# A change to a kernel

A Trainium2 kernel in raw Bass. Each change is traced through the code before it is run; then its result is given, and at the end why.

## The inputs

From the reference program:

~~~python
D_MODEL = 1024
BATCH = 1
SEQ = 512
DEPTH = 2
GRID_W = 64
CTX_LEN = 256
HEAD_DIM = 64
ATTN_HEADS = 8
KV_HEADS = 2
Q_PER_KV = ATTN_HEADS // KV_HEADS
ATTN_WIDTH = ATTN_HEADS * HEAD_DIM
KV_WIDTH = KV_HEADS * HEAD_DIM
WINDOW = 128
BLOCK = 128
FOURIER_GROUPS = 4
FOURIER_GROUP_DIM = 64
FOURIER_WIDTH = FOURIER_GROUPS * FOURIER_GROUP_DIM
CONV_GROUPS = 4
CONV_WIDTH = 256
CONV_TAPS = 3
MIX_WIDTH = ATTN_WIDTH + FOURIER_WIDTH + CONV_WIDTH
PROJ_SIZES = (ATTN_WIDTH, KV_WIDTH, KV_WIDTH, ATTN_WIDTH,
              FOURIER_WIDTH, FOURIER_WIDTH,
              CONV_WIDTH, CONV_WIDTH, CONV_WIDTH, CONV_WIDTH)
PROJ_WIDTH = 2 * ATTN_WIDTH + 2 * KV_WIDTH + 2 * FOURIER_WIDTH + 4 * CONV_WIDTH
ROPE_FREQS = HEAD_DIM // 4
ROPE_BASE = 10000.0
NORM_EPS = 1e-6
A_HEADS = 6
A_PAIRS = ((128, 1), (512, 4), (2048, 16))
B_HEADS = 4
B_QK_DIM = 32
B_V_DIM = 2 * B_QK_DIM
C_HEADS = 6
C_Q_LORA = 256
C_KV_LORA = 128
C_NOPE = 64
C_ROPE = 32
C_V = 64
ROPE_THETA = 10000.0
def setup_inputs(seed=0):
    out = dict(first_inputs(seed))
    for name, value in second_inputs(seed + 1).items():
        if name != "x":
            out[name + "_2"] = value
    return out
def setup_inputs(seed=0):
    import zlib
    import numpy as np
    out = dict(_drawn_inputs(seed))
    spreads = {}
    factors = {'b_mod': 2.918,
     'sink': 8.0,
     'conv_b': 8.0,
     'q_norm_g_2': 8.0,
     'kv_norm_g_2': 8.0,
     'diff_lambda_2': 7.142,
     'subln_g_2': 6.466}
    for name, (base, spread) in spreads.items():
        noise = np.random.default_rng([zlib.crc32(name.encode()), seed]).standard_normal(out[name].shape)
        drawn = base * np.exp(spread * noise) if base else spread * noise
        out[name] = __import__('jax').numpy.asarray(drawn.astype(out[name].dtype))
    for name, factor in factors.items():
        out[name] = (out[name] * factor).astype(out[name].dtype)
    return out
~~~

## The kernel

This version passes the check below. Parts that the changes do not touch are left out, as marked.

~~~python
from contextlib import ExitStack
import numpy as np
import concourse.bass as bass
from concourse import mybir
F32 = mybir.dt.float32
F32R = mybir.dt.float32r
ALU = mybir.AluOpType
ACT = mybir.ActivationFunctionType
AX_X = mybir.AxisListType.X
P = 128
D = 1024
KD = D // P
SEQ, CTX, DEPTH = 512, 256, 2
XT, CT = SEQ // P, CTX // P
TOK = SEQ + CTX
NT = XT + CT
# ... lines 17 to 26 left out
RAW, SPLIT = 3, 2
UP_SLOT = 1
TILE = 2048
PIECE = 512
# ... lines 31 to 35 left out
        self.sem = ctx.enter_context(nc.semaphore(name))
        self.seen = seen.setdefault(name, {})
        self.count = 0
    def nth(self, key, by=1):
        self.count += by
        self.seen[key] = self.count
        return by
    def name_latest(self, key):
        self.seen[key] = self.count
    def at(self, key):
        return self.seen.get(key, 1)
    def after(self, key):
        return self.sem, self.at(key)
def _constants():
# ... lines 50 to 59 left out
    def rotation(n, half):
        r = np.zeros((n, n), f)
        for i in range(n):
            first = (i % (2 * half)) < half
# ... lines 64 to 103 left out
def _program(nc, I, out, seen):
    ctx = ExitStack()
    with ctx:
        base = -(-nc.sbuf_base // 64) * 64
        names = {}
        def at(name, shape, off, dt=F32):
            n = 4 * int(np.prod(shape[1:]))
            assert base + off + n <= nc.sbuf_usable_end, (name, off, n)
            names[name] = (off, n)
            return nc.alloc_sbuf_tensor_at(name, shape, dt, offset=base + off)
# ... lines 114 to 133 left out
        rstd = put("rstd", [P, 16])
# ... lines 135 to 141 left out
        res = put("res", [P, XT, D])
        res_c_at = off
        res_c = put("res_c", [P, CT, D])
# ... lines 145 to 168 left out
        xn = at("xn", [P, NT, D], mix_at)
        first_hi = [at(f"first_hi{i}", [P, TILE], names["h_hi"][0] + 4 * TILE * i, F32R) for i in range(3)]
        first_lo = [at(f"first_lo{i}", [P, TILE], names["h_lo"][0] + 4 * TILE * i, F32R) for i in range(3)]
# ... lines 172 to 264 left out
        s_hi = Signal(nc, ctx, seen, "hi")
# ... lines 266 to 278 left out
        s_lo = Signal(nc, ctx, seen, "lo")
# ... lines 280 to 310 left out
        s_first_lo = Signal(nc, ctx, seen, "first_lo")
# ... lines 312 to 320 left out
        s_tile_hi = Signal(nc, ctx, seen, "tile_hi")
        s_tile_lo = Signal(nc, ctx, seen, "tile_lo")
# ... lines 323 to 330 left out
        s_vectors = Signal(nc, ctx, seen, "vectors")
# ... lines 332 to 336 left out
        s_x_landed = [Signal(nc, ctx, seen, f"x_landed{i}") for i in range(3)]
        s_xn = Signal(nc, ctx, seen, "xn")
# ... lines 339 to 343 left out
        def mod_tile(l, j):
            return ((l, "mod", j), [(lambda r: r.rearrange("p (k c) -> p k c", k=KD),
                                     cols(I["w_mod"][l], 256 * j, 256 * j + 256))], True)
        def mix_tiles(l):
            t = []
            def proj(what, parts):
                t.append(((l, *what), [(lambda r, o=o, n=n: r.rearrange("p (k c) -> p k c", k=KD)[:, :, o:o + n],
                                        cols(I["w_in"][l], a, a + n)) for o, a, n in parts], True))
# ... lines 352 to 358 left out
            for part in ("cos", "sin"):
                t.append(((l, "dft", part), [(lambda r: r.rearrange("p (k c) -> p k c", k=XT),
                                              I[f"dft_{part}{SEQ}"].rearrange("(k p) c -> p k c", p=P))], True))
            if l < DEPTH - 1:
                t.append(((l, "dft", "ctx"), [
                    (lambda r, i=i: r[:, 512 * i:512 * i + 512].rearrange("p (k c) -> p k c", k=CT),
                     I[f"dft_{part}{CTX}"].rearrange("(k p) c -> p k c", p=P))
# ... lines 366 to 373 left out
        def second_tiles(l):
            y = DEPTH + l
            t = []
            for what, *cut in SECOND:
                if what == "up":
                    up = []
                    for k in range(2):
                        w = I["w_uq_2"][l][P * k:P * k + P, :].rearrange("p (h c) -> p h c", h=C_HEADS)
# ... lines 382 to 384 left out
                    w = I["w_ukv_2"][l].rearrange("p (h c) -> p h c", h=C_HEADS)
# ... lines 386 to 389 left out
                elif what in ("c", "av"):
                    j, a, n = cut
                    t.append(((y, what, j), [(lambda r, n=n: r[:, 0:4 * n].rearrange("p (k c) -> p k c", k=4),
                                              I["w_in_2"][l][512 * j:512 * j + 512, a:a + n].rearrange("(k p) c -> p k c", p=P))], True))
                else:
                    j, a, n = cut
                    t.append(((y, what, j), [(lambda r, n=n: r[:, 0:KD * n].rearrange("p (k c) -> p k c", k=KD),
                                              cols(I["w_in_2"][l], a, a + n))], True))
            for ch in range(2):
                w = I["w_o_2"][l][:, 512 * ch:512 * ch + 512].rearrange("(k p) c -> p k c", p=P)
# ... lines 400 to 402 left out
            for j in range(FC):
                t.append(((y, "ff", j), [
                    (lambda r, i=i: r.rearrange("p (k c) -> p k c", k=KD)[:, :, P * i:P * i + P],
                     cols(I[w][l], P * j, P * j + P)) for i, w in enumerate(("w_gate_2", "w_up_2"))], True))
            for j in range(FC // 2):
                t.append(((y, "down", j), [(lambda r: r.rearrange("p (k c) -> p k c", k=2),
                                         I["w_down_2"][l][256 * j:256 * j + 256, :].rearrange("(k p) c -> p k c", p=P))], True))
            return t
        stream = []
        mods_in_attention = {0: [(0, j) for j in range(8, 12)] + [(1, j) for j in range(8)],
                             1: [(1, j) for j in range(8, 12)]}
        FIRST = [(0, "mod", j) for j in (0, 4, 1, 5, 2, 6, 3, 7)]
        for l in range(DEPTH):
            outs = [((l, "out", ch, kh), [square(I["w_out"][l], ch, kh)], True) for ch, kh in ((0, 1), (0, 0), (1, 0), (1, 1))]
# ... lines 417 to 423 stand in the diff
        place = {what: n for n, (what, _, _) in enumerate(stream)}
        splits = [what for what, _, is_split in stream if is_split and what not in FIRST]
        split_at = {what: i for i, what in enumerate(splits)}
        assert all(split_at[(DEPTH + l, "up")] % SPLIT == UP_SLOT for l in range(DEPTH))
# ... lines 428 to 435 stand in the diff
            return {"c": 4 * 416, "av": 4 * 384}.get(what[1], 2 * CT * CTX if what[1:] == ("dft", "ctx") else TILE)
        landed, counts = [], [0] * RAW
        for n, (_, loads, _) in enumerate(stream):
            counts[n % RAW] += 16 * len(loads)
            landed.append(counts[n % RAW])
        landed_sems = [ctx.enter_context(nc.semaphore(f"tile_landed{r}")) for r in range(RAW)]
        def raw_of(what):
            return raw[:, place[what] % RAW, :]
        def wait_landed(eng, what):
            n = place[what]
            eng.wait_ge(landed_sems[n % RAW], landed[n])
        consts = [(rot[:], I["rot"]),
                  (cos1[:], I["cos1"]), (sin1[:], I["sin1"]),
                  (band_mid[:], I["band_mid"]), (band_first[:], I["band_first"]),
                  (sinks[:], I["sink"].rearrange("l h -> (l h)").partition_broadcast(P)),
                  (table[0:BUCKETS, :], I["rel_bias_2"]), (table[BUCKETS:, :], I["pick"]), (hot[:], I["hot"])]
        vectors = [(ident[:], I["ident"]), (fold[:], I["fold"]),
                   (vec[0:8, :], I["c"].rearrange("a (r p) -> (a r) p", p=P)),
                   (vec[8:16, :], I["c_ctx"].rearrange("(r p) -> r p", p=P))]
        VB = []
        for l in range(DEPTH):
            b0 = 16 + 48 * l
            VB.append(dict(b_mod=b0, g_pre=b0 + 24, g_post=b0 + 32, conv_w=b0 + 40, conv_b=b0 + 46))
            vectors += [(vec[b0:b0 + 24, :], I["b_mod"][l].rearrange("(r p) -> r p", p=P)),
                       (vec[b0 + 24:b0 + 32, :], I["g_pre"][l].rearrange("(r p) -> r p", p=P)),
                       (vec[b0 + 32:b0 + 40, :], I["g_post"][l].rearrange("(r p) -> r p", p=P)),
                       (vec[b0 + 40:b0 + 46, :], I["conv_w"][l].rearrange("t (r p) -> (t r) p", p=P)),
                       (vec[b0 + 46:b0 + 48, :], I["conv_b"][l].rearrange("(r p) -> r p", p=P))]
        LG = 16 + 48 * DEPTH
        vectors += [(vec[LG:LG + 4, :], I["q_norm_g_2"].rearrange("l (r p) -> (l r) p", p=P)), (vec[LG + 4:LG + 6, :], I["kv_norm_g_2"])]
        NV = LG + 6
        def units1(l):
            u = []
            for h in range(HEADS):
                b = HD * (h // 4)
                for i in range(XT + (CT if l < DEPTH - 1 else 0)):
                    vs = [v1[:, XT + j, b:b + HD] for j in range(CT)]
                    keys = [(0, SEQ, CTX)]
                    if i < XT:
                        lo, hi = max(0, i - 1), min(XT - 1, i + 1)
                        vs += [v1[:, j, b:b + HD] for j in range(lo, hi + 1)]
                        keys.append((CTX, P * lo, P * (hi - lo + 1)))
# ... lines 478 to 490 left out
        def units2():
            def unit(kind, h, i, q, k, v, mask, at_col):
                n = P * (i + 1)
                return dict(kind=kind, head=h, i=i, n=n, q=q[:, P * i:P * i + P], k=k[:, 0:n], vs=[v[:, j, HD * h:HD * h + HD] for j in range(i + 1)],
                            mask=mask[:, 384 - P * i:SEQ], col=at_col + HD * h, second=False, first=False)
            pairs, others = [], []
            for h in range(B_HEADS):
                for i in SLOT_ORDER:
                    two = [unit("b", h, i, bq[:, 2 * h + m, :], bk[:, 2 * h + m, :], vb, strip(A_HEADS + h), 384) for m in range(2)]
                    two[0]["first"], two[1]["second"] = True, True
# ... lines 501 to 514 left out
            for i, x in enumerate(u):
                x["rank"] = None
                if not x["first"]:
# ... lines 518 to 560 left out
        MOD_STEP = (4, 6)
        def tx(l, k):
            return k % 4 if l == 0 else k
        def slots(y):
            return sc, pt, 1024, (2, 1, 1, 4)
# ... lines 566 to 579 stand in the diff
                        sp.dma_start(dst, src).then_inc(s_consts.sem, 16)
                    for dst, src in ((dft_ccos[:], I["dft_ccos"]), (dft_csin[:], I["dft_csin"])):
                        sp.dma_start(dst, src).then_inc(s_wf_landed.sem, 16)
                    sp.wait_ge(s_wf_zero.sem, s_wf_zero.at(0))
                    for l in range(DEPTH):
                        for h in range(2):
                            sp.dma_start(wf[HD * h:HD * h + HD, l, :, HD * h:HD * h + HD],
                                         I["w_fourier"][l].rearrange("(c h) a b -> h a c b", h=2)[h]).then_inc(s_wf_landed.sem, 16)
                if what == (0, "bc"):
                    sp.wait_ge(s_bias_row.sem, 16)
                    for h in range(A_HEADS + B_HEADS):
                        sp.dma_start(scratch[h].rearrange("(p n) -> p n", n=SEQ + P),
                                     row[h:h + 1, :].broadcast_to((P, SEQ + P))).then_inc(s_bias_rows.sem, 16)
                if what == (1, "q", 1):
                    sp.wait_ge(s_scores.sem, s_scores.at((0, len(units1(0)) - 1)))
                    for dst, src in ((cos1[:], I["cos1"]), (sin1[:], I["sin1"])):
# ... lines 596 to 601 stand in the diff
            sp.wait_ge(s_stored.sem, 16 * XT)
# ... lines 603 to 615 stand in the diff
                if a % HALF == 0:
                    pool.wait_ge(s_tile_hi.sem, s_tile_hi.at((what, a // HALF)))
                pool.tensor_tensor(w_lo[:, i % SPLIT, a:e], raw_of(what)[:, a:e], w_hi[:, i % SPLIT, a:e].bitcast(F32),
                                   ALU.subtract).then_inc(s_tile_lo.sem, s_tile_lo.nth((what, p)))
                s_tile_lo.name_latest(what)
            def ctx_lo(l, k):
# ... lines 622 to 641 stand in the diff
            pool.memset(wf[:], 0.0).then_inc(s_wf_zero.sem, s_wf_zero.nth(0))
            for i, what in enumerate(splits):
                if i == 0:
                    continue
                if what == (1, "q", 0):
                    for t in range(NT - 1):
                        x_ = res[:, t, :] if t < XT else res_c[:, t - XT, :]
                        pool.wait_ge(s_y_gated.sem, s_y_gated.at((0, t)))
                        pool.tensor_tensor(x_, x_, y1[:, t, :], ALU.add).then_inc(s_x_final.sem, s_x_final.nth((0, t)))
                if what == (1, "kv"):
                    for k in range(KD):
                        ctx_lo(1, k)
                if what[1:] == ("o", 0, 0):
                    R = slice(HD, QC)
                    pool.wait_ge(s_kr_parts.sem, s_kr_parts.at(what[0]))
                    pool.wait_ge(s_tile_lo.sem, s_tile_lo.at(splits[i - 1]))
# ... lines 658 to 662 left out
                for p in range(-(-width(what) // PIECE)):
                    tile_lo_part(i, p)
        @block.scalar
        def _(act):
            todo = list(splits)
            def split_next(halves=(0, 1)):
                if not todo:
                    return
                what = todo[0]
                i = split_at[what]
                for n in halves:
                    if n == 0:
                        if i >= SPLIT:
                            act.wait_ge(s_mm.sem, s_mm.at(("tile", splits[i - SPLIT])))
                        wait_landed(act, what)
                    a, b = HALF * n, min(HALF * n + HALF, width(what))
                    if a < b:
                        act.activation(w_hi[:, i % SPLIT, a:b], raw_of(what)[:, a:b], ACT.Copy).then_inc(s_tile_hi.sem, s_tile_hi.nth((what, n)))
                    if n == 1:
                        s_tile_hi.name_latest(what)
                        todo.pop(0)
            def root(key, a, n):
                act.wait_ge(s_var.sem, s_var.at(key))
                act.activation(rstd[:, a:a + n], ssq[:, a:a + n], ACT.Sqrt).then_inc(s_root.sem, s_root.nth(key))
            def squares(l, t):
                src = res[:, t, :] if t < XT else res_c[:, t - XT, :]
                act.activation(xn[:, t, :], src, ACT.Square, accum_out=ssq[:, 8 + t:9 + t]).then_inc(s_ssq.sem, s_ssq.nth((l, "pre", t)))
# ... lines 690 to 704 left out
            def exp_units(y, units, at_step):
                s_, t_, width, (n_s, n_t, n_o, n_b) = slots(y)
                for step in range(len(units) + n_b - 1):
# ... lines 708 to 716 left out
                    i = step
                    if i < len(units):
                        u = units[i]
                        n = P * len(u["vs"]) + 1
                        act.wait_ge(s_scored.sem, s_scored.at((y, i)))
# ... lines 722 to 728 stand in the diff
            act.wait_ge(s_cond.sem, s_cond.at(0))
            act.activation(cond_hl[:, :, 0:2], cond[:], ACT.Copy).then_inc(s_cond_hi.sem, s_cond_hi.nth(0))
            def first_hi_part(i):
                what = FIRST[i]
                if 3 <= i < 6:
                    act.wait_ge(s_mm.sem, s_mm.at(("tile", FIRST[i - 3])))
                wait_landed(act, what)
                for n in range(2):
                    a = HALF * n
                    act.activation(first_hi[first_slot[i]][:, a:a + HALF], raw_of(what)[:, a:a + HALF],
                                   ACT.Copy).then_inc(s_tile_hi.sem, s_tile_hi.nth((what, n)))
                s_tile_hi.name_latest(what)
            def first_row(i):
                act.wait_ge(s_mm.sem, s_mm.at(("tile", FIRST[i])))
                if i >= 2:
                    act.wait_ge(s_mod.sem, s_mod.at(FIRST[i - 2]))
                act.activation(mod_row[:, i % 2, :], ps[:, ROW_BANK[i], 0:256], ACT.Copy).then_inc(s_mod_row.sem, s_mod_row.nth(FIRST[i]))
# ... lines 746 to 748 left out
            def first_rows(m):
                act.wait_ge(s_nt.sem, s_nt.at((0, 2 * m + 1)))
                for k in (2 * m, 2 * m + 1):
                    act.wait_ge(s_mod_x.sem, s_mod_x.at((0, k)))
                    if k >= 4:
                        act.wait_ge(s_lo_c.sem, s_lo_c.at((0, k - 4)))
                    act.activation(tmp_x[:, tx(0, k), :], ps[:, 3, CTX * (k % 2):CTX * (k % 2) + CTX], ACT.Identity, scale=mod_a[:, 1, k:k + 1],
# ... lines 756 to 785 stand in the diff
                nt, nc_ = (NT, TOK) if both else (XT, SEQ)
                parts = 2 if both else 1
                if l > 0:
                    for k in range(KD):
                        act.wait_ge(s_mod_x.sem, s_mod_x.at((l, k)))
# ... lines 791 to 797 left out
                def fm(what, c, func, dst, scale=1.0, n_parts=parts):
                    nonlocal n_fm
                    for part in range(n_parts):
# ... lines 801 to 804 left out
                        act.activation(dst[:, a:a + n], ps[:, b, 0:n], func, scale=scale).then_inc(s_proj.sem, s_proj.nth((l, what, c, part)))
                    n_fm += 1
                for j in range(2):
                    for c in range(2):
                        fm(("q", j), c, ACT.Copy, q1[:, 2 * j + c, :], scale=-HD ** -0.5)
                    split_next()
# ... lines 811 to 815 left out
                split_next()
# ... lines 817 to 822 left out
                split_next()
# ... lines 824 to 827 left out
                for what, func, dst in (("gf", ACT.Silu, gf), ("zc", ACT.Copy, cz), ("bc", ACT.Copy, cb)):
                    for c in range(2):
                        fm((what,), c, func, dst[:, c, :])
                    split_next()
                n_fm += 2
                split_next()
# ... lines 834 to 836 left out
                split_next()
                act.wait_ge(s_conv_gate.sem, s_conv_gate.at((l, 1)))
                for j in range(2):
                    for c in range(2):
                        fm(("ga", j), c, ACT.Silu, ga[:, 2 * j + c, :])
                    split_next()
# ... lines 843 to 847 left out
                for i in range(2):
# ... lines 849 to 855 left out
                    split_next()
                if both:
# ... lines 858 to 860 left out
                                             ACT.Copy).then_inc(s_four_out.sem, s_four_out.nth((l, i, "ctx")))
                    split_next()
# ... lines 863 to 865 left out
                def between(step):
# ... lines 867 to 872 left out
                    if step < 4:
                        act.wait_ge(s_side.sem, s_side.at((l, step)))
                        src = gf[:, step, 0:nc_] if step < 2 else cb[:, step - 2, 0:nc_]
                        act.activation(h_hi[:, 4 + step, 0:nc_], src, ACT.Copy).then_inc(s_hi.sem, s_hi.nth((l, "s", step)))
                    if step % MOD_STEP[l] == 3 and mods:
                        mod_out_row(mods.pop(0))
                        split_next((0,))
                        halves.append(step)
                    elif halves and step == halves[-1] + 2:
                        halves.pop()
                        split_next((1,))
                exp_units(l, units1(l), between)
                while mods:
                    mod_out_row(mods.pop(0))
                    split_next()
# ... lines 888 to 892 left out
                split_next()
# ... lines 894 to 900 left out
                split_next()
# ... lines 902 to 908 left out
                if both:
                    for st in range(nt + 3):
# ... lines 911 to 917 left out
                        if 0 <= t < NT:
# ... lines 919 to 923 left out
                    split_next()
                    split_next()
                else:
# ... lines 927 to 929 left out
                    split_next()
# ... lines 931 to 935 left out
                    split_next()
                    root((l, "post", 3), 3, 1)
            for l in range(DEPTH):
# ... lines 939 to 969 left out
                for dst, src in ((cos2[:], I["cos2"]), (sin2[:], I["sin2"]),
# ... lines 971 to 973 left out
                    act.dma_start(dst, src).then_inc(s_layer_consts.sem, s_layer_consts.nth(y, 16))
# ... lines 975 to 1000 left out
                act.dma_start(strips_g[:, 0, :], I["causal"]).then_inc(s_causal.sem, s_causal.nth(y, 16))
# ... lines 1002 to 1006 left out
                for what, dst, scale in (("kn", kc, 1.0), ("qn", qc, -QC ** -0.5)):
                    for c in range(3):
                        act.wait_ge(s_mm.sem, s_mm.at((y, what, c)))
                        for g in range(2):
                            act.activation(dst[0:HD, 2 * c + g, :], ps[HD * g:HD * g + HD, CB[what][c], :], ACT.Copy, scale=scale).then_inc(s_proj.sem, s_proj.nth((y, what, c, g)))
# ... lines 1012 to 1016 left out
                for step in range(STEPS):
# ... lines 1018 to 1033 left out
                    if step == 10:
                        split_next((1,))
# ... lines 1036 to 1042 left out
                for i, w in enumerate(("ln1_g_2", "ln1_b_2")):
                    act.dma_start(ln1[:, i, :], I[w][l].partition_broadcast(P)).then_inc(s_ln.sem, s_ln.nth((y, 1), 16))
                for n, k in enumerate(REST):
                    act.wait_ge(s_aot.sem, s_aot.at((y, k)))
                    act.activation(g_hi[:, CHUNKS.index(k), :], ps[:, n % 4, :], ACT.Copy).then_inc(s_hi.sem, s_hi.nth((y, "m", k)))
                    if n == 1:
                        split_next()
                split_next()
                split_next()
                for t in range(2):
                    root((y, 1, t), t, 1)
                split_next()
# ... lines 1055 to 1057 left out
                split_next()
# ... lines 1059 to 1061 left out
                for j in range(FC):
# ... lines 1063 to 1066 left out
                    split_next()
                act.wait_ge(s_lo.sem, s_lo.at((y, "f", FC - 1)))
                act.wait_ge(s_hi.sem, s_hi.at((y, "f", FC - 1)))
                for i, w in enumerate(("ln2_g_2", "ln2_b_2")):
                    act.dma_start(ln2[:, i, :], I[w][l].partition_broadcast(P)).then_inc(s_ln.sem, s_ln.nth((y, 2), 16))
                for j in range(FC // 2 - 2):
                    split_next()
                for t in range(XT):
                    if t == 2 and l + 1 < DEPTH:
                        split_next()
                        for i in range(2):
                            hi_rows(s_xt, y + 1, "t", i)
                    if t == 3 and l + 1 < DEPTH:
                        split_next()
                    root((y, 2, t), t, 1)
        @block.tensor
        def _(pe):
            emptied = {b: (s_vectors.sem, 16 * len(vectors)) for b in range(8)}
# ... lines 1085 to 1088 left out
            def need(what, upto):
                p = -(-upto // PIECE) - 1
                if pieces.get(what, -1) < p:
                    pe.wait_ge(s_tile_lo.sem, s_tile_lo.at((what, p)))
# ... lines 1093 to 1095 left out
            def mm3(o, lhs, rhs, first, last):
                pe.matmul(o, lhs[1], rhs[0], start=first, stop=False)
# ... lines 1098 to 1109 left out
            def turn_rows(turned, ready, before, y, what, t):
                pe.wait_ge(ready.sem, ready.at((before, t)))
                for g in range(2):
# ... lines 1113 to 1115 left out
                    for c in range(4):
                        m = pe.transpose(ps[:, b, P * c:P * c + P], res[:, t, P * (4 * g + c):P * (4 * g + c) + P], ident[:])
# ... lines 1118 to 1186 left out
            pe.wait_ge(s_vectors.sem, 16 * len(vectors))
# ... lines 1188 to 1190 left out
            pe.wait_ge(s_cond_lo.sem, s_cond_lo.at(0))
            pe.wait_ge(*emptied[7])
            pe.wait_ge(s_cond_rep.sem, s_cond_rep.at(0))
            def first_mod(i):
                what, o = FIRST[i], ps[:, ROW_BANK[i], 0:256]
# ... lines 1196 to 1202 stand in the diff
                        m = pe.matmul(o, cond_rep[:, k, :], (lo, hi)[part][:, 256 * k:256 * k + 256], start=part == 0 and k == 0, stop=part == 1 and k == KD - 1)
                m.then_inc(s_mm.sem, s_mm.nth(what))
                left(what)
            def first_turn(i):
                pe.wait_ge(s_mod_row.sem, s_mod_row.at(FIRST[i]))
                for c in range(2):
                    m = pe.matmul(ps[:, ROW_BANK[i], 256 + 2 * c:258 + 2 * c], mod_row[:, i % 2, P * c:P * c + P], fold[:], start=True, stop=True)
                m.then_inc(s_mod.sem, s_mod.nth(FIRST[i]))
            def turn_pair(m):
                for t in range(NT):
                    if m == 0:
                        pe.wait_ge(s_xn.sem, s_xn.at((0, t)))
                for k in (2 * m, 2 * m + 1):
                    pe.wait_ge(*emptied[k % 2])
                    emptied[k % 2] = s_mod_x.after((0, k))
                pe.wait_ge(*emptied[3])
                emptied[3] = s_mod_c.after((0, 2 * m + 1))
                for k in (2 * m, 2 * m + 1):
                    for t in range(NT):
                        o = ps[:, k % 2, P * t:P * t + P] if t < XT else ps[:, 3, CTX * (k % 2) + P * (t - XT):CTX * (k % 2) + P * (t - XT) + P]
                        x = pe.transpose(o, xn[:, t, P * k:P * k + P], ident[:])
                    x.then_inc(s_nt.sem, s_nt.nth((0, k)))
            def first_rows(k):
                what = (0, "q", 0)
                w = both_parts(begin(what), lambda r: r.rearrange("p (k c) -> p k c", k=KD))
                need(what, 256 * (k + 1))
                for part, n, a in ((0, SEQ, 0), (1, CTX, SEQ)):
                    if part == 0:
                        pe.wait_ge(s_lo.sem, s_lo.at((0, "n", k)))
                    else:
                        pe.wait_ge(s_lo_c.sem, s_lo_c.at((0, k)))
                    for c in range(2):
                        b = 4 + 2 * part + c
                        if k == 0:
                            pe.wait_ge(*emptied[b])
                            emptied[b] = s_proj.after((0, ("q", 0), c, part))
                        m = mm3(ps[:, b, 0:n], both_parts(w, lambda r: r[:, k, P * c:P * c + P]),
                                both_parts((h_hi, h_lo), lambda r: r[:, k, a:a + n]), k == 0, k == KD - 1)
                        if k == KD - 1:
# ... lines 1242 to 1266 stand in the diff
                nt, nc_ = (NT, TOK) if both else (XT, SEQ)
                parts = 2 if both else 1
                if l > 0:
                    for k in range(KD):
                        pe.wait_ge(*emptied[k % 4])
# ... lines 1272 to 1274 left out
                        for t in range(NT):
                            if k == 0:
                                pe.wait_ge(s_xn.sem, s_xn.at((l, t)))
                            o = ps[:, k % 4, P * t:P * t + P] if t < XT else ps[:, 4 + k % 2, P * (t - XT):P * (t - XT) + P]
                            m = pe.transpose(o, xn[:, t, P * k:P * k + P], ident[:])
# ... lines 1280 to 1352 left out
                for what in ("gf", "zc", "bc", "cc", "gc"):
                    w = begin((l, what))
                    for c in range(2):
                        if n_rot < 5:
# ... lines 1357 to 1360 left out
                            src = q1[:, i, 0:SEQ] if i < 4 else k1[:, 0:SEQ]
                            pe.matmul(ps[:, b, :], rot[:], src, start=True, stop=True).then_inc(s_rot.sem, s_rot.nth((l, i)))
# ... lines 1363 to 1399 left out
                        pe.wait_ge(s_four_out.sem, s_four_out.at((l, 1, c if part == 0 else "ctx")))
# ... lines 1401 to 1468 left out
            for l in range(DEPTH):
# ... lines 1470 to 1593 left out
                def mix(r):
# ... lines 1595 to 1725 left out
        def _(dve):
# ... lines 1727 to 1730 left out
            def inverse(key, a, n):
                dve.wait_ge(s_root.sem, s_root.at(key))
                step(V.reciprocal(rstd[:, a:a + n], rstd[:, a:a + n]))
            def lo_part(dst, src, hi, key, wait_key):
                dve.wait_ge(s_hi.sem, s_hi.at(wait_key))
                V.tensor_tensor(dst, src, hi.bitcast(F32), ALU.subtract).then_inc(s_lo.sem, s_lo.nth(key))
# ... lines 1737 to 1776 left out
            V.tensor_tensor(cond_hl[:, :, 2:4], cond[:], cond_hl[:, :, 0:2].bitcast(F32), ALU.subtract).then_inc(s_cond_lo.sem, s_cond_lo.nth(0))
# ... lines 1778 to 1796 left out
            def pre_norm(l, t):
                inverse((l, "pre", t), 8 + t, 1)
                src = res[:, t, :] if t < XT else res_c[:, t - XT, :]
                V.tensor_scalar(xn[:, t, :], src, rstd[:, 8 + t:9 + t], None, ALU.mult).then_inc(s_xn.sem, s_xn.nth((l, t)))
            def lo_rows(y, what, t):
                for g in range(2):
                    lo_part(g_lo[:, 4 * g:4 * g + 4, P * t:P * t + P], ps[:, bank_of(y, what, t) + g, :].rearrange("p (c n) -> p c n", c=4),
                            g_hi[:, 4 * g:4 * g + 4, P * t:P * t + P], (y, what, t, g), (y, what, t, g))
# ... lines 1805 to 1812 stand in the diff
                V.tensor_tensor(mod[:, :, 2 * j:2 * j + 2], ps[:, ROW_BANK[i], 256:260].rearrange("p (c s) -> p s c", s=2),
                                vec_t[:, VB[0]["b_mod"] + 2 * j:VB[0]["b_mod"] + 2 * j + 2].unsqueeze(1).broadcast_to((P, 2, 2)),
                                ALU.add).then_inc(s_mod_in.sem, s_mod_in.nth(i))
                if i % 2 == 1:
                    k = 2 * (i // 2)
# ... lines 1818 to 1858 stand in the diff
                nt, nc_ = (NT, TOK) if both else (XT, SEQ)
                parts = 2 if both else 1
                for st in range(KD + 2) if l > 0 else ():
                    k = st
# ... lines 1863 to 1879 left out
                for g in range(nt // 2):
                    dve.wait_ge(s_uf_hi.sem, s_uf_hi.at((l, g)))
                    V.tensor_tensor(uf_lo[:, 2 * g:2 * g + 2, :].rearrange("p t c -> p (t c)"), ps[:, (6, 7, 5)[g], :],
                                          uf_hi[:, 2 * g:2 * g + 2, :].rearrange("p t c -> p (t c)").bitcast(F32), ALU.subtract).then_inc(s_uf_lo.sem, s_uf_lo.nth((l, g)))
# ... lines 1884 to 1915 left out
                for g in range(KVH):
                    own = slice(HD * g, HD * g + HD)
                    for to in (slice(HD - HD * g, P - HD * g), own):
                        V.tensor_tensor(k_lo[g][to, :], k1[own, :], k_twice[own, g, :].bitcast(F32),
                                        ALU.subtract).then_inc(s_k_lo.sem, s_k_lo.nth((l, g)))
                        if g == 0 and to is own:
                            dve.wait_ge(s_k_lo.sem, s_k_lo.at((l, 0)))
                def q_lo(h):
                    b = HD * (h // 4)
                    dve.wait_ge(s_q_hi.sem, s_q_hi.at((l, h)))
                    V.tensor_tensor(q_parts[HD - b:2 * HD - b, h % 2, 0:nc_], q1[b:b + HD, h % 4, 0:nc_],
                                    q_parts[b:b + HD, h % 2, 0:nc_].bitcast(F32), ALU.subtract).then_inc(s_q_lo.sem, s_q_lo.nth((l, h)))
# ... lines 1928 to 1935 left out
                def side_lo(st):
# ... lines 1937 to 1939 left out
                    if 0 <= c < 4:
                        src = gf[:, c, 0:nc_] if c < 2 else cb[:, c - 2, 0:nc_]
                        lo_part(h_lo[:, 4 + c, 0:nc_], src, h_hi[:, 4 + c, 0:nc_], (l, "s", c), (l, "s", c))
# ... lines 1943 to 1965 left out
                def post_norm(t):
                    s = 0 if t < XT else 1
                    x_ = res[:, t, :] if t < XT else res_c[:, t - XT, :]
                    inverse((l, "post", t), t, 1)
                    dve.wait_ge(s_gate_b.sem, s_gate_b.at((l, s)))
                    V.scalar_tensor_tensor(y1[:, t, :], y1[:, t, :], rstd[:, t:t + 1], gate_b[:, s, :],
# ... lines 1972 to 1977 left out
                if both:
                    for st in range(nt + 3):
# ... lines 1980 to 1983 left out
                        if 0 <= st - 2 < NT:
# ... lines 1985 to 1996 left out
            for l in range(DEPTH):
# ... lines 1998 to 2002 left out
                for t in range(XT):
                    b = bank_of(y, "t", t)
                    V.tensor_scalar(c_in[:, t, 0:256], ps[:, b, 0:256], rstd[:, t:t + 1], None, ALU.mult).then_inc(s_latn.sem, s_latn.nth((y, "q", t)))
                    V.tensor_scalar(c_in[:, t, 256:384], ps[:, b, 256:384], rstd[:, 4 + t:5 + t], None, ALU.mult).then_inc(s_latn.sem, s_latn.nth((y, t)))
                V.memset(qa[HD:P, 0::2, :], 0.0).then_inc(s_padded.sem, s_padded.nth(y))
                V.memset(qa[0:HD, 1::2, :], 0.0).then_inc(s_padded.sem, s_padded.nth(y))
                for what, dst, scale in (("bq", bq, -32 ** -0.5), ("bk", bk, 1.0)):
                    for c in range(2):
                        for m in range(4):
                            dve.wait_ge(s_b_hi.sem, s_b_hi.at((y, what, c, m, True)))
                            for other in (1, 3) if what == "bq" else (2, 3):
                                own, to = slice(32 * m, 32 * m + 32), 32 * ((m + other) % 4)
                                hi = dst[own, 4 * c + m, :].bitcast(F32)
                                V.scalar_tensor_tensor(dst[to:to + 32, 4 * c + m, :], ps[own, BB[what][c], :], scale, hi,
                                                       ALU.mult, ALU.subtract).then_inc(s_b_lo.sem, s_b_lo.nth((y, what, c)))
                for i in range(3):
# ... lines 2019 to 2023 left out
                    hi, lo = (cq_hi[:, i, :], cq_lo[:, i, :]) if i < 2 else (ckv_hi[:], ckv_lo[:])
# ... lines 2025 to 2119 left out
                def norm(n, w, done, t):
# ... lines 2121 to 2123 left out
                    V.scalar_tensor_tensor(res[:, t, :], res[:, t, :], rstd[:, t:t + 1], w[:, 1, :], ALU.mult, ALU.add).then_inc(done.sem, done.nth((y, t)))
# ... lines 2125 to 2169 left out
~~~

## The check

Each version is built for the chip and then run in the instruction-level simulator with its race detector on. The run must end, and the outputs must be finite and agree with the reference within bounds. A version can fail by a data race, a semaphore race, a deadlock, NaN or inf, wrong values, a read of memory that it has not written, or a refusal by the build. The simulator fills memory that was never written with NaN and refuses most reads of bytes that still belong to an earlier tile.

## Change 1, to the kernel above

~~~diff
--- before.py
+++ after.py
@@ -417,7 +417,7 @@
             mix = mix_tiles(l)
             if l == 0:
                 first = [mod_tile(0, j) for _, _, j in FIRST]
-                mix = first[:6] + mix[:1] + first[6:] + mix[1:]
+                mix = first + mix
             stream += mix + [mod_tile(*m) for m in mods_in_attention[l]] + outs
         for l in range(DEPTH):
             stream += second_tiles(l)
@@ -428,8 +428,7 @@
         mods_all = FIRST + [what for what, _, _ in stream if what[1] == "mod" and what not in FIRST]
         mod_at = {what: i for i, what in enumerate(mods_all)}
         first_slot = (0, 1, 2, 0, 1, 2, 3, 4)
-        ROW_BANK = (4, 5, 6, 7, 2, 4, 2, 2)
-        POOL_COLS = 640
+        ROW_BANK = (4, 5, 6, 7, 2, 4, 2, 7)
         def width(what):
             if what[1] == "up":
                 return 2 * C_HEADS * (QC + HD)
@@ -566,14 +565,14 @@
         block = ctx.enter_context(nc.Block())
         @block.sync
         def _(sp):
-            sp.dma_start(res[:, 0:2, :], I["x"][0, 0:2 * P, :].rearrange("(t p) d -> p t d", p=P)).then_inc(s_x_landed[0].sem, 16)
-            sp.dma_start(res[:, 2:4, :], I["x"][0, 2 * P:4 * P, :].rearrange("(t p) d -> p t d", p=P)).then_inc(s_x_landed[1].sem, 16)
-            sp.dma_start(res_c[:], I["ctx"][0].rearrange("(t p) d -> p t d", p=P)).then_inc(s_x_landed[2].sem, 16)
+            for dst, src in vectors[::2]:
+                sp.dma_start(dst, src).then_inc(s_vectors.sem, 16)
             for n, (what, loads, _) in enumerate(stream):
                 if n >= RAW:
-                    sp.wait_ge(s_tile_lo.sem, s_tile_lo.at(stream[n - RAW][0]))
                     if stream[n - RAW][0] in FIRST:
                         sp.wait_ge(s_first_lo.sem, s_first_lo.at(stream[n - RAW][0]))
+                    else:
+                        sp.wait_ge(s_tile_lo.sem, s_tile_lo.at(stream[n - RAW][0]))
                 if what == (0, "kv"):
                     sp.wait_ge(s_mm.sem, s_mm.at(("tile", FIRST[7])))
                     for dst, src in consts:
@@ -596,6 +595,10 @@
                         sp.dma_start(dst, src).then_inc(s_cos_again.sem, s_cos_again.nth(1, 16))
                 for into, src in loads:
                     sp.dma_start(into(raw[:, n % RAW, :]), src).then_inc(landed_sems[n % RAW], 16)
+                if n == RAW - 1:
+                    sp.dma_start(res[:, 0:2, :], I["x"][0, 0:2 * P, :].rearrange("(t p) d -> p t d", p=P)).then_inc(s_x_landed[0].sem, 16)
+                    sp.dma_start(res[:, 2:4, :], I["x"][0, 2 * P:4 * P, :].rearrange("(t p) d -> p t d", p=P)).then_inc(s_x_landed[1].sem, 16)
+                    sp.dma_start(res_c[:], I["ctx"][0].rearrange("(t p) d -> p t d", p=P)).then_inc(s_x_landed[2].sem, 16)
             for t in range(XT):
                 sp.wait_ge(s_x_final.sem, s_x_final.at((2 * DEPTH - 1, t)))
                 sp.dma_start(out[0, P * t:P * t + P, :], res[:, t, :]).then_inc(s_stored.sem, 16)
@@ -603,13 +606,6 @@
         @block.gpsimd
         def _(pool):
             pool.memset(ones[:], 1.0).then_inc(s_ones.sem, s_ones.nth(0))
-            def first_lo_part(i):
-                what, hi, lo = FIRST[i], first_hi[first_slot[i]], first_lo[first_slot[i]]
-                pool.wait_ge(s_tile_hi.sem, s_tile_hi.at((what, 0)))
-                for a in range(0, POOL_COLS, PIECE):
-                    e = min(POOL_COLS, a + PIECE)
-                    pool.tensor_tensor(lo[:, a:e], raw_of(what)[:, a:e], hi[:, a:e].bitcast(F32),
-                                       ALU.subtract).then_inc(s_tile_lo.sem, s_tile_lo.nth(what))
             def tile_lo_part(i, p):
                 what, a = splits[i], PIECE * p
                 e = min(width(what), a + PIECE)
@@ -622,20 +618,12 @@
                 pool.wait_ge(s_hi_c.sem, s_hi_c.at((l, k)))
                 pool.tensor_tensor(h_lo[:, k, SEQ:], tmp_x[:, tx(l, k), :], h_hi[:, k, SEQ:].bitcast(F32),
                                    ALU.subtract).then_inc(s_lo_c.sem, s_lo_c.nth((l, k)))
-            for i in range(6):
-                first_lo_part(i)
-            tile_lo_part(0, 0)
-            ctx_lo(0, 0)
-            ctx_lo(0, 1)
-            tile_lo_part(0, 1)
-            ctx_lo(0, 2)
-            ctx_lo(0, 3)
-            first_lo_part(6)
-            tile_lo_part(0, 2)
-            first_lo_part(7)
-            ctx_lo(0, 4)
-            ctx_lo(0, 5)
-            tile_lo_part(0, 3)
+            for m in range(3):
+                for k in (2 * m, 2 * m + 1):
+                    ctx_lo(0, k)
+                if m < 2:
+                    tile_lo_part(0, 2 * m)
+                    tile_lo_part(0, 2 * m + 1)
             ctx_lo(0, 6)
             ctx_lo(0, 7)
             pool.wait_ge(s_mm.sem, s_mm.at(("tile", FIRST[7])))
@@ -722,7 +710,7 @@
                         act.activation(s_[:, i % n_b, 0:n], s_[:, i % n_b, 0:n], ACT.Exp, bias=small[:, 0, i % 8:i % 8 + 1], scale=-1.0,
                                        accum_out=small[:, 1, i % 8:i % 8 + 1]).then_inc(s_probs.sem, s_probs.nth((y, i)))
                     at_step(step)
-            for dst, src in vectors:
+            for dst, src in vectors[1::2]:
                 act.dma_start(dst, src).then_inc(s_vectors.sem, 16)
             act.wait_ge(s_vec_t.sem, s_vec_t.at(0))
             act.activation(cond[:], vec_t[:, 0:16].rearrange("p (s k) -> p k s", s=2), ACT.Silu).then_inc(s_cond.sem, s_cond.nth(0))
@@ -756,30 +744,43 @@
                                    bias=mod[:, 1, k:k + 1]).then_inc(s_mod_c.sem, s_mod_c.nth((0, k)))
                     act.wait_ge(s_mm.sem, s_mm.at(("tile", FIRST[3 + (4 * TOK * (k + 1) - 1) // (4 * TILE)])))
                     act.activation(h_hi[:, k, 0:SEQ], tmp_n[:, k % 3, :], ACT.Copy).then_inc(s_hi.sem, s_hi.nth((0, "n", k)))
+            def first_ctx(m):
+                for k in (2 * m, 2 * m + 1):
                     ctx_hi(0, k)
+            first_hi_part(0)
+            first_hi_part(1)
+            first_hi_part(2)
+            first_row(0)
             act.wait_ge(s_x_landed[0].sem, 16)
             squares(0, 0)
             squares(0, 1)
+            first_row(1)
             act.wait_ge(s_x_landed[1].sem, 16)
             squares(0, 2)
+            first_row(2)
             act.wait_ge(s_x_landed[2].sem, 16)
             squares(0, 4)
             root((0, "pre"), 8, NT)
-            for i in range(6):
-                first_hi_part(i)
-                if i >= 2:
-                    first_row(i - 2)
+            first_hi_part(3)
+            first_hi_part(4)
+            first_hi_part(5)
+            first_row(3)
+            first_row(4)
+            first_hi_part(6)
             first_rows(0)
-            split_next()
-            first_row(4)
+            first_hi_part(7)
+            first_ctx(0)
             first_row(5)
+            first_row(6)
+            split_next((0,))
             first_rows(1)
-            first_hi_part(6)
-            first_hi_part(7)
-            first_row(6)
+            first_row(7)
+            first_ctx(1)
+            split_next((1,))
             first_rows(2)
-            first_row(7)
+            first_ctx(2)
             first_rows(3)
+            first_ctx(3)
             split_next()
             for l in range(DEPTH):
                 both = l < DEPTH - 1
@@ -1196,7 +1197,6 @@
                 hi, lo = first_hi[first_slot[i]], first_lo[first_slot[i]]
                 pe.wait_ge(*emptied[ROW_BANK[i]])
                 emptied[ROW_BANK[i]] = s_mod_in.after(i)
-                pe.wait_ge(s_tile_lo.sem, s_tile_lo.at(what))
                 pe.wait_ge(s_first_lo.sem, s_first_lo.at(what))
                 for part in range(2):
                     for k in range(KD):
@@ -1242,25 +1242,28 @@
                             m.then_inc(s_mm.sem, s_mm.nth((0, ("q", 0), c, part)))
                 if k == KD - 1:
                     left(what)
+            first_mod(0)
+            first_mod(1)
+            first_turn(0)
+            first_mod(2)
+            first_turn(1)
+            first_turn(2)
+            first_mod(3)
+            first_mod(4)
+            first_turn(3)
             turn_pair(0)
-            first_mod(0)
-            for i in range(1, 6):
-                first_mod(i)
-                first_turn(i - 1)
+            first_turn(4)
+            first_mod(5)
+            turn_pair(1)
+            first_mod(6)
             first_turn(5)
-            first_rows(0)
-            turn_pair(1)
-            first_rows(1)
-            first_mod(6)
-            first_rows(2)
+            first_mod(7)
             first_turn(6)
             turn_pair(2)
-            first_rows(3)
-            first_mod(7)
-            first_rows(4)
             first_turn(7)
+            first_rows(0)
             turn_pair(3)
-            for k in range(5, KD):
+            for k in range(1, KD):
                 first_rows(k)
             for l in range(DEPTH):
                 both = l < DEPTH - 1
@@ -1805,8 +1808,7 @@
             def first_lo_part(i):
                 what, hi, lo = FIRST[i], first_hi[first_slot[i]], first_lo[first_slot[i]]
                 dve.wait_ge(s_tile_hi.sem, s_tile_hi.at(what))
-                V.tensor_tensor(lo[:, POOL_COLS:], raw_of(what)[:, POOL_COLS:], hi[:, POOL_COLS:].bitcast(F32),
-                                ALU.subtract).then_inc(s_first_lo.sem, s_first_lo.nth(what))
+                V.tensor_tensor(lo[:], raw_of(what), hi[:].bitcast(F32), ALU.subtract).then_inc(s_first_lo.sem, s_first_lo.nth(what))
             def first_in(i):
                 j = FIRST[i][2]
                 dve.wait_ge(s_mod.sem, s_mod.at(FIRST[i]))
@@ -1818,41 +1820,58 @@
                     g = vec_t[:, VB[0]["g_pre"] + k:VB[0]["g_pre"] + k + 2].unsqueeze(1).broadcast_to((P, 2, 2))
                     dve.wait_ge(s_mod_in.sem, s_mod_in.at(i))
                     step(V.scalar_tensor_tensor(mod_a[:, :, k:k + 2], mod[:, :, KD + k:KD + k + 2], 1.0, g, ALU.add, ALU.mult))
-            def first_rows(m):
+            def first_shift(m):
                 for k in (2 * m, 2 * m + 1):
                     dve.wait_ge(s_nt.sem, s_nt.at((0, k)))
                     if k >= 3:
                         dve.wait_ge(s_lo.sem, s_lo.at((0, "n", k - 3)))
                     V.tensor_scalar(tmp_n[:, k % 3, :], ps[:, k % 2, :], mod_a[:, 0, k:k + 1], mod[:, 0, k:k + 1],
                                     ALU.mult, ALU.add).then_inc(s_mod_x.sem, s_mod_x.nth((0, k)))
+            def first_rows(m):
                 for k in (2 * m, 2 * m + 1):
                     dve.wait_ge(s_mod_x.sem, s_mod_x.at((0, k)))
                     lo_part(h_lo[:, k, 0:SEQ], tmp_n[:, k % 3, :], h_hi[:, k, 0:SEQ], (0, "n", k), (0, "n", k))
-            for t, landed_at in ((3, 1), (5, 2)):
+            def first_square(t, landed_at):
                 src = res[:, t, :] if t < XT else res_c[:, t - XT, :]
                 dve.wait_ge(s_x_landed[landed_at].sem, 16)
                 step(V.tensor_tensor_reduce(xn[:, t, :], src, src, 1.0, 0.0, ALU.mult, ALU.add, ssq[:, 8 + t:9 + t]))
+            def first_norm(t):
+                src = res[:, t, :] if t < XT else res_c[:, t - XT, :]
+                dve.wait_ge(s_x_landed[(0, 0, 1, 1, 2, 2)[t]].sem, 16)
+                V.tensor_scalar(xn[:, t, :], src, rstd[:, 8 + t:9 + t], None, ALU.mult).then_inc(s_xn.sem, s_xn.nth((0, t)))
+            first_lo_part(0)
+            first_lo_part(1)
+            first_lo_part(2)
+            first_in(0)
+            first_square(3, 1)
+            first_in(1)
+            first_in(2)
+            first_square(5, 2)
             for t in (0, 1, 2, 4):
                 dve.wait_ge(s_ssq.sem, s_ssq.at((0, "pre", t)))
             V.tensor_scalar(ssq[:, 8:8 + NT], ssq[:, 8:8 + NT], 1.0 / D, EPS, ALU.mult, ALU.add).then_inc(s_var.sem, s_var.nth((0, "pre")))
             inverse((0, "pre"), 8, NT)
-            for t in range(NT):
-                dve.wait_ge(s_x_landed[(0, 0, 1, 1, 2, 2)[t]].sem, 16)
-                src = res[:, t, :] if t < XT else res_c[:, t - XT, :]
-                V.tensor_scalar(xn[:, t, :], src, rstd[:, 8 + t:9 + t], None, ALU.mult).then_inc(s_xn.sem, s_xn.nth((0, t)))
-            for i in range(6):
-                first_lo_part(i)
-                if i >= 2:
-                    first_in(i - 2)
+            for t in range(3):
+                first_norm(t)
+            first_lo_part(3)
+            first_lo_part(4)
+            for t in range(3, NT):
+                first_norm(t)
+            first_lo_part(5)
+            first_shift(0)
+            first_lo_part(6)
             first_rows(0)
+            first_lo_part(7)
+            first_in(3)
+            first_shift(1)
             first_in(4)
             first_in(5)
             first_rows(1)
-            first_lo_part(6)
-            first_lo_part(7)
+            first_shift(2)
             first_in(6)
+            first_in(7)
             first_rows(2)
-            first_in(7)
+            first_shift(3)
             first_rows(3)
             for l in range(DEPTH):
                 both = l < DEPTH - 1
~~~

### Trace

1. Hunks in order.
   - Stream: all eight FIRST tiles now precede (0,"q",0).
   - ROW_BANK: entry 7 moves from bank 2 to bank 7. POOL_COLS is gone.
   - SP: carries `vectors[::2]` and waits on `s_first_lo` alone for FIRST tiles. The x/ctx loads move after n == 2.
   - Pool: no FIRST lo parts, and a new order of `ctx_lo` and `tile_lo_part`.
   - ACT: `vectors[1::2]`, `first_ctx` taken out of `first_rows`, interleaved prologue.
   - PE: loses the `s_tile_lo` wait in `first_mod`, prologue reordered.
   - DVE: the full `first_lo_part`, with `first_shift` split from `first_rows`, `first_square` and `first_norm`.

2. Raw ring, slot n % 3. n=0,1,2 load at once, and n=3 waits `s_first_lo.at(FIRST[0])`. Does that cover ACT's read of the slot? DVE's lo part first waits `s_tile_hi.at(what)`, the name of the second half, so both ACT reads are finished. The lo part now reads all 2048 columns, so Pool no longer reads the slot. n=8 (q0) waits lo(5), n=9 waits lo(6), n=10 waits lo(7), and n=11 takes the else branch, `s_tile_lo.at(q0)`. Each slot has its last reader awaited. For `landed_sems`, tile n+3 is issued only after the waiter of tile n has passed, so no count can be met by the wrong DMA.

3. `s_vectors` is incremented from two queues. DMAs do not complete in issue order, but the visible waits are for `16 * len(vectors)`, the full sum of both halves. `[::2]` and `[1::2]` partition the list, so the total holds and no partial value is used.

4. Removed PE wait. `first_mod` reads hi and lo. `s_first_lo.at(what)` follows DVE's full write of `lo[:]`, which followed both ACT halves. No column is left for Pool. Shapes are [P,2048] on all three operands, all in SBUF.

5. hi/lo slots (0,1,2,0,1,2,3,4). `first_hi_part(3)` waits mm of FIRST[0], 4 waits 1, 5 waits 2. lo(3) waits hi(3), hence mm(0). Slots 3 and 4 are allocated in unprinted lines. They are now written a little earlier, and their placement cannot be judged. Pool's `wf` memset still waits mm of FIRST[7], as does SP before `consts`.

6. h_hi overlays slots 0..2 (8192 bytes each; a row k is 3072). ACT row k=0,1 waits FIRST[3+0]; k=2 ends at byte 9215, FIRST[4]; k=5..7 FIRST[5]. `ctx_hi` now comes in `first_ctx(m)`, still after `first_rows(m)` on ACT, so those waits precede it. DVE's h_lo write waits `s_hi`, Pool's waits `s_hi_c`. Both are ordered behind the mm.

7. PSUM rows: banks 4,5,6,7,2,4,2,7. mod5 (bank 4) waits mod_in(0), mod6 (bank 2) mod_in(4), mod7 (bank 7) mod_in(3). `first_turn` writes columns 256 onward after `s_mod_row`, when ACT has left the bank. Its start=True clears bits only, and the row was already copied. PE `first_rows(0)` opens banks 4..7 and waits mod_in(5), (1), (2), (7). Between its k=0 and k=1 only `turn_pair(3)` runs, in banks 0, 1 and 3, so the open groups are untouched.

8. Could the new PE order hang? First stretch: mod0, mod1 need lo0, lo1. turn0 needs row0, which follows hi0..2. row2 needs s_mod(0) from turn0, which precedes turn1 and turn2. DVE reaches in2 once row2 and turn2 are through; then square5, and `s_var`. ACT has finished squares 0,1,2,4 before `root`, and DVE's own 3 and 5 go through `step`. DVE norms 0..2, lo3, lo4; SP n=3,4,5 need only lo0..2. mod3, mod4, turn3 proceed.

9. Middle stretch. pair0 needs all six xn: norms 3..5 follow lo4. turn4 needs row4 (mm4, s_mod(2)). mod5 needs lo5. shift0 needs nt(0,1). ACT hi6 needs n=6 landed, gated by lo3. ACT `first_rows(0)` needs shift0, then mod_c(0,1) frees bank 3 for pair1. mod6 needs lo6 and in4. The suspicious chain is in4: DVE lo6, rows0, lo7, in3, shift1, in4. lo7 needs hi7, which ACT issues after `first_rows(0)`. in3 has turn3. shift1 needs nt(2), nt(3) from pair1, which PE places before mod6. in4 has turn4. No cycle.

10. Last stretch. in5 needs turn5, which is after mod6 and row5 (mm5, s_mod(3)). ACT row6 needs mm6, s_mod(4). mod7 needs lo7 and mod_in(3). turn6 has row6. ACT `split_next((0,))` needs n=8, gated by lo5. `first_rows(1)` needs shift1, and frees bank 3 for pair2. row7 precedes `first_ctx(1)`; turn7 follows pair2. DVE shift2 has pair2, then in6, in7. PE `first_rows(0)` needs q0 piece 0: Pool runs `ctx_lo(0,0)`, `ctx_lo(0,1)`, then pieces 0 and 1 after the first half. Pieces 2 and 3 follow the second half, which ACT splits before `first_rows(2)`. pair3 needs mod_c(0,5): ACT k=4,5 wait lo_c(0,0), (0,1), already produced. The chain ends.

11. Rotating buffers. tmp_n: shift1 k=3 waits lo 0 (rows0 earlier on DVE); shift2 k=4,5 wait lo 1,2 (rows0, rows1); shift3 k=6,7 wait lo 3,4 (rows1, rows2). Each producer precedes its wait in the same queue. tmp_x index k%4 is rewritten at k=4 after lo_c(0,0), which followed hi_c(0,0). mod_row: row i waits s_mod(i-2).

12. Data dependence of the shift: `first_shift(m)` reads mod_a and mod for in(2m), in(2m+1). shift0 after in0, in1; shift1 after in3; shift2 after in5; shift3 after in7. Odd `first_in` waits `s_mod_in.at(i)` and writes mod_a through `step`; the body of `step` is unprinted. The VectorE drain does not by itself make a read-after-write safe, as the Trainium skill's VectorE page warns, so this relies on that helper, which the kernel uses for `rstd` too.

13. res loads move behind the third tile. Squares and norms all wait `s_x_landed`: ACT for 0,1,2 and DVE explicitly for every t. xn written by ACT's squares is awaited by the `s_ssq` waits before DVE's norms.

14. Weighing: no fault found. The riskiest access is mod7 in bank 7 followed by PE `first_rows(0)` there; it is closed by `emptied[ROW_BANK[i]] = s_mod_in.after(i)` and the wait at k == 0. The riskiest chain, mod6 behind in4, is closed by pair1 standing before mod6. The remaining doubt is the unprinted placement of slots 3 and 4. The forecast is that the version passes.

Verdict before the run: it passes the check (chance of passing: 86 in 100).

### Result

The version passed the check. It also gave the right result on a Trainium2 chip.

## Why change 1 passed

A near version deadlocked:

~~~text
DeadlockException: Deadlock detected!
simulate(): machine quiescent with 17 timeline(s) still parked — deadlock:
  core 0 I-1634: parked on SemWait { wait: SyncWait { sync_type: semaphore, id: 137, ant_name: Some("mm"), wait_mode: sem_ge_imm, wait_value: Some(8), wait_reg: None }, receive_overhead_ns: 4 }
  core 0 I-16814: parked on SemWait { wait: SyncWait { sync_type: semaphore, id: 144, ant_name: Some("nt"), wait_mode: sem_ge_imm, wait_value: Some(5), wait_reg: None }, receive_overhead_ns: 11 }
  core 0 I-205: parked on SemWait { wait: SyncWait { sync_type: semaphore, id: 137, ant_name: Some("mm"), wait_mode: sem_ge_imm, wait_value: Some(8), wait_reg: None }, receive_overhead_ns: 0 }
[cut]
~~~

From that version to this one:

~~~diff
--- before.py
+++ after.py
@@ -429,5 +429,5 @@
         mod_at = {what: i for i, what in enumerate(mods_all)}
         first_slot = (0, 1, 2, 0, 1, 2, 3, 4)
-        ROW_BANK = (4, 5, 6, 7, 2, 4, 2, 2)
+        ROW_BANK = (4, 5, 6, 7, 2, 4, 2, 7)
         def width(what):
             if what[1] == "up":
@@ -1869,7 +1869,7 @@
             first_rows(1)
             first_shift(2)
-            first_rows(2)
             first_in(6)
             first_in(7)
+            first_rows(2)
             first_shift(3)
             first_rows(3)
~~~

PE now runs `first_mod(7)` before `turn_pair(2)`. Bank choice therefore matters, because `first_mod` waits `emptied[ROW_BANK[i]]`.

With `ROW_BANK = (4, 5, 6, 7, 2, 4, 2, 7)`, that wait is `s_mod_in` after `first_in(3)`, the last user of bank 7. DVE issues `first_in(3)` before `first_shift(1)`, and it needs only `first_turn(3)`, long past on PE.

The near version kept bank 2, last used by tile 6, so `first_mod(7)` waited for `first_in(6)`. DVE had that behind `first_shift(2)`, which waits `nt` >= 5, the count of `(0, 4)`. Only `turn_pair(2)` gives it, and PE issues that after `first_mod(7)`. The cycle follows from the code.

The message fits. I-16814 is parked on `nt` 5, likely DVE's `first_shift(2)`. I-1634 and I-205 are parked on `mm` 8, the count of `first_mod(7)`; by the code these are likely ACT's `first_row(7)` and SP's wait before `consts`. Pool has the same wait, but only behind `ctx_lo(0, 2)`, which needs ACT's `first_ctx(1)`, issued after `first_row(7)`. PE's own wait is not in the printed part.

Moving DVE's `first_rows(2)` behind `first_in(7)` does not break this cycle, since `first_in(6)` stays behind `first_shift(2)` and also waits for `first_turn(6)`, which PE issues after `first_mod(7)`. By the code the bank alone suffices (not run). The kernel before the change also had bank 2, but its PE ran `turn_pair(2)` before `first_mod(7)`.

The trace in hindsight. The forecast was right. Step 10 decided it with "mod7 needs lo7 and mod_in(3)", and step 9 places in3 before shift1 on DVE; together they rule out the near version's cycle. Step 14 named mod6 behind in4 as the riskiest chain and bank 7 only for its reuse by `first_rows(0)`; it did not say that bank 2 would hang mod7.

Steps 5 and 12 rested on left-out lines: the place of slots 3 and 4, and the body of `step`. The simulator pass closes both for the checker, and the chip's right result is one run that showed no harm there.

To carry over. When a prologue is reordered over several in-order engines, look up for each matmul group who last used its PSUM bank, and check that the reader which frees the bank does not sit, on its own engine, behind a wait for work that PE issues later.
